# A change to a kernel

A Trainium2 kernel in Tile. Each change is traced through the code before it is run; then its result is given, and at the end why.

## The inputs

From the reference program:

~~~python
D_MODEL = 1024
BATCH = 1
SEQ = 512
DEPTH = 1
EPS = 1e-6
A_HEAD_DIM = 64
A_HEADS_PER_GROUP = 4
A_GROUPS = ((128, 1), (512, 4), (2048, 16))
A_HEADS = A_HEADS_PER_GROUP * len(A_GROUPS)
A_WIDTH = A_HEADS * A_HEAD_DIM
A_OUT = A_HEADS_PER_GROUP * A_HEAD_DIM
A_ROT_DIM = A_HEAD_DIM // 4
A_ROPE_THETA = 500000.0
B_HEADS = 8
B_NOPE = 64
B_ROPE = 32
B_QK = B_NOPE + B_ROPE
B_V = 64
B_Q_RANK = 512
B_KV_RANK = 256
B_ROPE_THETA = 10000.0
B_BLOCK = 128
B_OUT = B_HEADS * B_V
D_FF = 4 * D_MODEL
IN_A = 3 * A_WIDTH
IN_B = B_Q_RANK + B_KV_RANK + B_ROPE
IN_G = 2 * D_MODEL
IN_TOTAL = IN_A + IN_B + IN_G
CHUNK = 64
Q_BLOCK = 128
NEG_BIG = -1e30
EXP_CLIP = 60.0
D_MIX = D_MODEL
N_MIXERS = 4
GROUP_W = D_MIX // N_MIXERS
S5_CH = 16
S5_GROUPS = GROUP_W // S5_CH
S5_STATE = 64
S5_DT_MIN = 1e-3
S5_DT_MAX = 1e-1
HG_HEADS = 4
HG_DH = GROUP_W // HG_HEADS
FOX_HEADS = 4
FOX_DH = GROUP_W // FOX_HEADS
ML_HEADS = 4
ML_DH = GROUP_W // ML_HEADS
ML_CONV = 4
F32 = jnp.float32
def setup_inputs(seed=0):
    out = dict(first_inputs(seed))
    for name, value in second_inputs(seed + 1).items():
        if name != "x":
            out[name + "_2"] = value
    return out
def setup_inputs(seed=0):
    import zlib
    import numpy as np
    out = dict(_drawn_inputs(seed))
    spreads = {}
    factors = {'b_gate': 7.981,
     's5_lambda_re_2': 64.0,
     's5_c_re_2': 2.726,
     'mix_gain_2': 5.301,
     'ln_mix_pre_2': 3.481,
     'ln_mix_post_2': 4.694,
     'ln_ffn_pre_2': 4.369,
     'ln_ffn_post_2': 22.994,
     's5_b_re_2': 2.791,
     's5_b_im_2': 2.947,
     's5_c_im_2': 5.696}
    for name, (base, spread) in spreads.items():
        noise = np.random.default_rng([zlib.crc32(name.encode()), seed]).standard_normal(out[name].shape)
        drawn = base * np.exp(spread * noise) if base else spread * noise
        out[name] = jnp.asarray(drawn.astype(out[name].dtype))
    for name, factor in factors.items():
        out[name] = (out[name] * factor).astype(out[name].dtype)
    return out
~~~

## The kernel

This version passes the check below. Parts that the changes do not touch are left out, as marked.

~~~python
import math
from contextlib import ExitStack, contextmanager
import numpy as np
import concourse.bass as bass
import concourse.tile as tile
from concourse import mybir
from concourse._compat import with_exitstack
F32 = mybir.dt.float32
F32R = mybir.dt.float32r
BF16 = mybir.dt.bfloat16
U32 = mybir.dt.uint32
I32 = mybir.dt.int32
AF = mybir.ActivationFunctionType
OP = mybir.AluOpType
AX = mybir.AxisListType
D = 1024
T = 512
# ... lines 18 to 25 stand in the diff
    u = {}
    qkv = {"q": 0, "k": 768, "v": 1536}
    def rows(k0, n):
        return [128 * (k0 + i) for i in range(n)]
    for g in range(3):
        for nm in ("q", "k", "v"):
# ... lines 32 to 41 left out
    for p in range(4):
        u["uq", p] = ("mla_w_uq", rows(0, 4), heads((2 * p, 2 * p + 1), 96, 0, 64))
        u["uk", p] = ("mla_w_ukv", rows(0, 2), heads((2 * p, 2 * p + 1), 128, 0, 64))
    for m in range(16):
        u["G", m] = ("w_in", rows(0, 8), list(range(3104 + 128 * m, 3232 + 128 * m)))
    for q in range(2):
# ... lines 48 to 60 stand in the diff
    for nm, c0 in (("hi", 768), ("hg", 1024), ("fv", 1792), ("mv", 2564), ("mo", 2820)):
        c = list(range(c0, c0 + 256))
        if nm == "hi":
# ... lines 64 to 77 stand in the diff
_o = 0
for _k, (_w, _r, _c) in UNITS.items():
    UOFF[_k] = _o
    _o += 128 * len(_r) * len(_c)
WTOTAL = _o
# ... lines 83 to 94 stand in the diff
    inv = f(theta) ** (-(np.arange(half, dtype=f) * f(2.0) / f(rot)))
    ang = tok.astype(f)[:, None] * inv[None, :].astype(f)
    c, s = np.cos(ang).astype(f), np.sin(ang).astype(f)
    return np.concatenate([c, c, -s, s], axis=1)
def _consts():
# ... lines 100 to 110 left out
    ms = [np.where(o, 0.0, NEG) for o in ok]
# ... lines 112 to 128 left out
def _hmasks():
    s = np.arange(128)[:, None] % 64
    t = np.arange(64)[None, :]
    m = [s == t]
    for L in (1, 2, 4, 8, 16, 32):
        m.append((s // (2 * L) == t // (2 * L)) & ((s // L) % 2 == 0) & ((t // L) % 2 == 1))
    return np.concatenate(m, 1).astype(np.uint32)
def pack(inp):
    inp = {k: np.asarray(v) for k, v in inp.items()}
    inp = {k: (v[0] if k.endswith("_2") else v) for k, v in inp.items()}
    wp = np.empty(WTOTAL, np.float32)
    for k, (w, r, c) in UNITS.items():
# ... lines 141 to 144 left out
        cs = slice(c0, c0 + len(c)) if c == list(range(c0, c0 + len(c))) else c
        blk = np.stack([a[i:i + 128][:, cs] for i in r], 1)
        wp[o:o + n] = blk.reshape(-1)
    pv = np.zeros((128, NPV), np.float32)
# ... lines 149 to 154 stand in the diff
        o, n = P2OFF[k]
        p2[0:a.shape[0], o:o + n] = a.reshape(a.shape[0], n)
    def gn(a):
        return a.reshape((8, 2) + a.shape[1:]).transpose((1, 2, 0) + tuple(range(3, a.ndim + 1))).reshape(
# ... lines 159 to 163 left out
    put("bim", gn(inp["s5_b_im_2"]))
    put("cre", gn(inp["s5_c_re_2"].transpose(0, 2, 1)))
    put("cim", gn(inp["s5_c_im_2"].transpose(0, 2, 1)))
    put("d", np.ascontiguousarray(inp["s5_d_2"].reshape(8, 32).T))
# ... lines 168 to 184 stand in the diff
    psum = ctx.enter_context(tc.tile_pool(name="ps", bufs=1, space=bass.MemoryType.PSUM))
    dram = ctx.enter_context(tc.tile_pool(name="scr", bufs=1, space=bass.MemoryType.DRAM))
    class CTX:
        pass
    @contextmanager
    def phase(name, **bufs):
        with ExitStack() as st:
            CTX.bufs = bufs
            for a, n in (("cp", "c"), ("sp", "s"), ("up", "u")):
                setattr(CTX, a, st.enter_context(tc.tile_pool(name=f"{n}_{name}", bufs=1, reuse_waits="tile")))
            yield
    def u(nm="u", dt=F32, tag="u"):
        if tag in GLOBAL:
            return gpool.tile([128, 512], dt, name=nm, tag=tag, bufs=GLOBAL[tag])
        return CTX.up.tile([128, 512], dt, name=nm, tag=tag, bufs=CTX.bufs[tag])
    def acc():
        return psum.tile([128, 512], F32, name="acc", tag="acc", bufs=4)
    def mps():
        return psum.tile([128, 512], F32, name="mps", tag="mps", bufs=2)
    def ops():
        return psum.tile([128, 512], F32, name="ops", tag="ops", bufs=2)
    def small(n, nm="s", bufs=8, p=128):
        return CTX.sp.tile([p, n], F32, name=nm, tag=f"s{nm}", bufs=bufs)
    pv = cp.tile([128, NPV], F32, name="pv")
# ... lines 209 to 211 left out
    cst = cp.tile([128, nr], F32, name="cstt")
# ... lines 213 to 215 left out
    ident, ones, tri = (cv(n) for n in ("ident", "ones", "tri"))
    identb = cp.tile([128, 128], BF16, name="identb")
    def pvc(k, i=0, n=1):
        o, _ = PV[k]
        return pv[:, o + i:o + i + n]
    def wload(keys, pieces=1, between=None, eng=DVE):
        tiles = []
# ... lines 223 to 243 left out
    def ktiles(units, col=0, n=128):
        return [(hi[:, k, col:col + n], lo[:, k, col:col + n]) for hi, lo in units for k in range(hi.shape[1])]
    def wtile(keys, eng=DVE):
        return ktiles([wload([key], eng=eng)[0] for key in keys])
    def wrows(nm, n, eng=DVE):
        return ktiles([wload([(nm, h)], eng=eng)[0] for h in range(len(TMK[n]))], 0, n)
    def mm3(ps, w, x, first, last):
        PE.matmul(ps, lhsT=w[0], rhs=x[0], start=first, stop=False)
        PE.matmul(ps, lhsT=w[0], rhs=x[1], start=False, stop=False)
        PE.matmul(ps, lhsT=w[1], rhs=x[0], start=False, stop=last)
    def split(src, scale=None, tag="u", nm="sp"):
        hi, lo = u(nm + "h", F32R, tag=tag), u(nm + "l", F32R, tag=tag)
# ... lines 256 to 263 left out
        return next(i for i in reversed(nc.cur_bb.bb.instructions) if i.engine == engine)
    ALL = slice(0, T)
    HALF = (slice(0, 256), slice(256, 512))
    def lin(ps, w, xs, ts=ALL, ks=None):
        n = len(xs)
        for k in ks or range(n):
            mm3(ps, w[k], (xs[k][0][:, ts], xs[k][1][:, ts]), k == 0, k == n - 1)
    def lin_fm(xs, keys, eng=DVE):
        ps = acc()
        lin(ps, wtile(keys, eng), xs)
        return ps
    @contextmanager
    def in_order(engine):
        ins = nc.cur_bb.bb.instructions
        mark = ins[-1]
        yield
        start = next(k for k in reversed(range(len(ins))) if ins[k] is mark) + 1
        prev = None
        for i in [i for i in ins[start:] if i.engine == engine]:
            if prev is not None:
                tc.add_manual_dep(i, prev.name, mybir.DependencyInfo(
# ... lines 285 to 301 stand in the diff
            A, B = head[:len(head) // 2], head[len(head) // 2:]
            half = lambda i: (ops if i in spare else acc)()[:, 0:256]
# ... lines 304 to 362 stand in the diff
        def __call__(self, n=1):
            for _ in range(n):
                f = None
                while self.plan:
# ... lines 367 to 375 left out
    def lin_tm(ps, xs, pick, w, c0, n):
        K = len(xs)
        for k in range(K):
            wh, wl = w[k]
            xh, xl = pick(xs[k][0]), pick(xs[k][1])
            mm3(ps, (xh, xl), (wh[:, c0:c0 + n], wl[:, c0:c0 + n]), k == 0, k == K - 1)
    class SumSq:
        def __init__(self):
# ... lines 384 to 390 stand in the diff
                    self.seen = {(h.start, h.stop) for h in HALF}
                    ACT.activation(self.t, src, AF.Square)
                else:
                    for h in HALF:
                        self.add(src[:, h], h, eng)
            elif n not in self.seen:
# ... lines 397 to 403 stand in the diff
                else:
                    (eng or DVE).tensor_tensor(self.t[:, ts], self.t[:, ts], s, op=OP.add)
        def sums(self, picks=None, ts=ALL):
            ps = mps()
# ... lines 408 to 421 left out
    def each(steps):
        for _ in steps:
            pass
    def rsq(dst, src, n, pre=None):
        each(rsq_steps(dst, src, n, pre))
    def rsq_steps(dst, src, n, pre=None):
        m, c = dst.shape
        w = cp.tile([128, 64], F32, name="rsq", tag="rsq", bufs=3)
# ... lines 430 to 439 left out
        for last in (False, False, True):
# ... lines 441 to 453 left out
    def spread(r, n=4):
        ps = mps()
        for i in range(n):
            PE.matmul(ps[:, 128 * i:128 * i + 128], lhsT=r[:, i:i + 1].to_broadcast([128, 128]), rhs=ident,
# ... lines 458 to 550 stand in the diff
        t = small(256, "rope", 2)[0:m]
        t1 = t[:, 0:h * rot].rearrange("p (h r) -> p h r", h=h)
# ... lines 553 to 557 left out
        eng.tensor_tensor(X, t1, t2, op=OP.add)
    def tokpick(j):
        return lambda a: a[:, 128 * j:128 * j + 128]
    def mix1(new):
        H = [u("H", tag="h") for _ in range(KD)]
        ropes = CTX.cp.tile([128, nm_ - nr], F32, name="ropes")
        maskb = CTX.cp.tile([128, 768], BF16, name="maskb")
        def rp(k, i, n):
# ... lines 566 to 572 stand in the diff
                xs.append(split(H[k], pvc("norm_mix_pre", k), tag="xs", nm="x"))
        NZ = 3
        inputs(-1)
        ws = [ktiles([w]) for w in wload([("Bz", m) for m in range(NZ)], 4, inputs)]
# ... lines 577 to 582 left out
        for k in range(KD):
            for m in range(NZ):
                mm3(zp[m], ws[m][k], xs[k], k == 0, k == KD - 1)
        zs, ssz = [], [SumSq(), SumSq()]
        def zsink(m, ps):
# ... lines 588 to 602 stand in the diff
        for c in range(2):
            for j in range(4):
# ... lines 605 to 607 left out
        r2 = small(4, "r2", 1)
# ... lines 609 to 616 left out
        mix = []
        for m in range(8):
# ... lines 619 to 623 left out
            lin(pa, ktiles([ua], 128 * (m % 4)), OA)
            lin(pb, ktiles([ub], 128 * (m % 2)), OB)
            ta, tb = gates[m], gates[8 + m]
            DVE.scalar_tensor_tensor(ta, ta, 1.0, pa, op0=OP.add, op1=OP.mult)
# ... lines 628 to 636 stand in the diff
        scr = dram.tile([3, T, 8], F32, name="scr")
        kpeT = u("kpeT")[0:32]
        QKV = {g: {} for g in range(3)}
        vd = [dram.tile([T, 256], F32, name=f"vd{g}") for g in range(3)]
        def gather_v(g):
            V = QKV[g]["v"] = []
            for b in range(5 if g == 0 else 4):
# ... lines 644 to 649 left out
                if g == 0:
                    lo, hi = max(128 * b - 64, 0), min(128 * b + 64, T)
# ... lines 652 to 762 left out
        st = [small(32, "st", 3) for _ in range(3)]
        stv = [t.rearrange("p (j e) -> p j e", j=4) for t in st]
        pos = {}
        class ItemA:
            def __init__(self, g, j0, e):
                self.g, self.j0, self.e = g, j0, e
                self.step = 2 if g else 1
                self.js = range(j0, j0 + self.step)
                self.nb = len(self.blocks(j0))
                self.W = sum(x[1] for x in self.blocks(j0))
# ... lines 773 to 819 left out
            def out(self):
# ... lines 821 to 823 left out
                po = pos[g, jp].rearrange("p (j h d) -> p j h d", j=2, h=4)
                PTv = self.view(self.PT, self.nb)
                for jj, j in enumerate(self.js):
                    for a in range(2):
                        h = 2 * a + e
                        for b, (c0, w, v) in enumerate(self.blocks(j)):
                            PE.matmul(po[:, j % 2, h], lhsT=PTv[0:w, jj, a, b],
                                      rhs=QKV[g]["v"][v][0:w, 64 * h:64 * h + 64], start=(b == 0),
                                      stop=(b == self.nb - 1))
# ... lines 833 to 839 stand in the diff
                for g in range(3):
                    nc.sync.dma_start(out=s5_[:, o, :, g], in_=scr[g].rearrange(pat, i=4))
# ... lines 842 to 871 left out
            def __init__(self, p, i, e):
                self.p, self.i, self.e = p, i, e
# ... lines 874 to 906 left out
            def end(self, o):
                tp = mps()
                for i in range(4):
                    PE.transpose(tp[:, 128 * i:128 * i + 128], o[:, 128 * i:128 * i + 128], ident)
                OB.append(split(tp, nm="ob", tag="h"))
# ... lines 912 to 969 left out
        fill.plan.extend(gate(m, "g") for m in order[14:16])
# ... lines 971 to 980 stand in the diff
            layer(todo, lambda key: [key], xs, sink, first=0 if g else HEAD, carry=carry)
            lead = 1 if g + 1 < len(sizes) else 0
            layer([x for m in range(n0 + n, n0 + n + lead) for x in tiles(m)], lambda key: [key], xs, sink)
            if g < len(between):
                with ExitStack() as st:
# ... lines 986 to 1005 stand in the diff
        hid = {}
        def sink(key, ps, ts):
            m = key[1]
            if m not in hid:
                hid[m] = u("hidh", F32R, tag="hid"), u("hidl", F32R, tag="hid")
            hi, lo = (t[:, ts] for t in hid[m])
            a = u("relu")[:, ts]
            ACT.activation(a, ps, AF.Relu)
            ACT.activation(hi, a, AF.Square)
# ... lines 1015 to 1028 stand in the diff
        eng.tensor_tensor(t[0], ar, br, op=OP.mult)
        eng.tensor_tensor(t[1], ai, bi, op=OP.mult)
        eng.tensor_tensor(re, t[0], t[1], op=OP.subtract)
        eng.tensor_tensor(t[0], ar, bi, op=OP.mult)
        eng.tensor_tensor(t[1], ai, br, op=OP.mult)
        eng.tensor_tensor(im, t[0], t[1], op=OP.add)
    class S5:
        def scalars(self):
            n5 = P2OFF["gb"][0]
            self.p2 = p2 = CTX.cp.tile([128, n5], F32, name="p2")
# ... lines 1039 to 1189 left out
    def mix2(carry, old, new, s5):
        o2, ow = P2OFF["gb"][0], P2OFF["wglu"][0]
        p2, wglu = CTX.cp.tile([128, ow - o2], F32, name="p2b"), u("wglu")
# ... lines 1193 to 1196 left out
        hm = u("hm", U32)[:, 0:448]
# ... lines 1198 to 1203 left out
        pre = carry[1]
        pre.rows()
        xs, rt, RX = pre.xs, pre.r, pre.R
        first = {}
        def first_sink(key, ps, ts):
            if key not in first:
                first[key] = u(key[0])
            DVE.tensor_tensor(first[key][:, ts], ps, RX[:, ts], op=OP.mult)
        layer([(nm, m) for nm in ("s5u", "hf", "hq") for m in range(2)], lambda key: [key], xs, first_sink,
              first=HEAD, carry=carry)
        rh = CTX.cp.tile([128, 4], F32, name="rh2")
# ... lines 1215 to 1223 stand in the diff
            w, ps = wtile([(nm, m)], eng), acc()
            lin(ps, w, xs, ks=range(0, 4))
            yield
# ... lines 1227 to 1229 left out
        def tm(nm, sink, n=256, eng=DVE):
# ... lines 1231 to 1237 left out
        plan = fill.plan
# ... lines 1239 to 1242 left out
        def two(nm, tag="u"):
# ... lines 1244 to 1316 left out
            DVE.tensor_scalar(hg_, pvc("mix_gain_2", 0, 2), 0.5, None, op0=OP.mult)
# ... lines 1318 to 1365 left out
                end = CTX.sp.tile([128, 4], F32, name="end", tag="end", bufs=3)[:, 0:n]
# ... lines 1367 to 1375 left out
        _, HV = two("hv", "g")
# ... lines 1377 to 1431 left out
            def sink(m, ps):
                z, y = u("cz", tag="g"), u("cy", tag="g")
                DVE.tensor_tensor(z, ps, RX, op=OP.mult)
                cw = lambda i: pc("conv")[:, 4 * (2 * half + m) + i:4 * (2 * half + m) + i + 1]
                ACT.activation(y, z, AF.Copy, scale=cw(3))
                for d in range(1, 4):
                    DVE.scalar_tensor_tensor(y[:, d:T], z[:, 0:T - d], cw(3 - d), y[:, d:T], op0=OP.mult, op1=OP.add)
                ACT.activation(z, y, AF.Tanh, scale=0.5)
                DVE.scalar_tensor_tensor(y, z, 1.0, y, op0=OP.add, op1=OP.mult)
                lst.append(y)
# ... lines 1442 to 1458 left out
            def sink(m, ps):
                for e in range(2):
                    h = 2 * m + e
                    rr = slice(64 * e, 64 * e + 64)
                    t = u("f" + nm, tag="g")
                    POOL.memset(t[64:97], 0.0)
                    DVE.scalar_tensor_tensor(t[0:64], ps[rr], sc, RX[rr], op0=OP.mult, op1=OP.mult)
                    ACT.activation(t[r1:r1 + 1], Frow[32 * h:32 * h + 1], AF.Copy, scale=sg)
                    POOL.memset(t[r2:r2 + 1], 1.0)
                    fqk[nm, h] = t
# ... lines 1469 to 1566 left out
        class Headnorm:
            def __init__(self, O, mul, extra, gi, nm):
                self.O, self.mul, self.extra, self.gi = O, mul, extra, gi
                self.res = [(u(nm + "h", F32R), u(nm + "l", F32R)) for _ in range(2)]
            def part(self, i):
                O = self.O[i]
# ... lines 1573 to 1585 left out
            def end(self, i):
                tp = mps()
                for a in range(2):
                    for j in range(2):
                        PE.transpose(tp[:, 256 * a + 128 * j:256 * a + 128 * j + 128],
                                     self.O[i][:, 256 * j + 128 * a:256 * j + 128 * a + 128], ident)
                for a in range(2):
                    g = pvc("mix_gain_2", self.gi + a)
                    hi, lo = (x[:, HALF[i]] for x in self.res[a])
                    src = tp[:, 256 * a:256 * a + 256]
                    ACT.activation(hi, src, AF.Copy, scale=g)
                    DVE.scalar_tensor_tensor(lo, src, g, hi.bitcast(F32), op0=OP.mult, op1=OP.subtract)
# ... lines 1598 to 1702 left out
        po = [ops(), ops()]
# ... lines 1704 to 1727 left out
        HO, _ = two("ho", "h")
# ... lines 1729 to 1739 left out
        MO, _ = two("mo")
# ... lines 1741 to 1765 left out
        ND = Headnorm(MO, lambda o, i: DVE.scalar_tensor_tensor(o, SOt[i], 1.0, o, op0=OP.add, op1=OP.mult),
                      half, 6, "yd")
# ... lines 1768 to 1787 stand in the diff
            if n == 4:
                ND.part(0)
                ND.part(1)
# ... lines 1791 to 1805 left out
    def ffn2(carry, old, new):
        pre = carry[1]
        pre.rows()
        R = pre.R
        hid, sil = {}, {}
        def sink(key, ps, ts):
            nm, m = key
            if nm == "gate":
                if m not in sil:
                    sil[m] = u("sil")
                a = sil[m][:, ts]
                DVE.tensor_tensor(a, ps, R[:, ts], op=OP.mult)
                ACT.activation(a, a, AF.Silu)
                return
            if m not in hid:
                hid[m] = u("hidh", F32R, tag="g"), u("hidl", F32R, tag="g")
            hi, lo = (t[:, ts] for t in hid[m])
            a = sil[m][:, ts]
# ... lines 1824 to 1833 stand in the diff
    with phase("f1", u=3, hid=14, s5=6):
        carry = ffn1(carry, hd[0], hd[1], s5)
    with phase("m2", u=19):
        carry = mix2(carry, hd[1], hd[2], s5)
    with phase("f2", u=6):
        ffn2(carry, hd[2], out)
def kernel(**inputs):
    import concourse.bacc as bacc
    from concourse.bass_utils import run_bass_kernel_spmd
    arrays = pack(inputs)
# ... lines 1844 to 1852 stand in the diff
~~~

## The check

Each version is built for the chip and then run in the instruction-level simulator with its race detector on. The run must end, and the outputs must be finite and agree with the reference within bounds. A version can fail by a data race, a semaphore race, a deadlock, NaN or inf, wrong values, a read of memory that it has not written, or a refusal by the build. The simulator fills memory that was never written with NaN and refuses most reads of bytes that still belong to an earlier tile. Tile gives a tile its slot at its first write; tiles of one tag take their slots in the order in which the code first writes them, while other ready work may be reordered; a deadlock over slots is found when the kernel is built.

## Change 1, to the kernel above

~~~diff
--- before.py
+++ after.py
@@ -18,8 +18,8 @@
 KD = D // 128
 EPS = 1e-6
 NEG = -1e30
-FF1 = (6, 6, 5, 5, 5, 5)
-FF2 = (8, 8, 6)
+FF1 = (6, 6, 6, 6, 4, 4)
+FF2 = (8, 6, 4, 4)
 TMK = {256: ((0, 4), (4, 4)), 268: ((0, 3), (3, 3), (6, 2)), 288: ((0, 3), (3, 3), (6, 2)),
        384: ((0, 2), (2, 2)), 512: ((0, 2),)}
 def _units():
@@ -48,13 +48,22 @@
         u["oa", q] = ("w_o_a", rows(0, 2), list(range(512 * q, 512 * q + 512)))
     for q in range(4):
         u["ob", q] = ("w_o_b", rows(0, 4), list(range(256 * q, 256 * q + 256)))
-    for m in range(8):
-        u["out", m] = ("w_out", rows(0, 8), list(range(128 * m, 128 * m + 128)))
+    def output(nm, w, ks):
+        for f in range(2):
+            for i in range(0, len(ks), 2):
+                u[nm, f, i // 2] = (w, [128 * k for k in ks[i:i + 2]], list(range(512 * f, 512 * f + 512)))
+    def grouped(nm, w, sizes):
+        for g, n in enumerate(sizes):
+            k0 = sum(sizes[:g])
+            if g + 1 < len(sizes):
+                output((nm, g), w, range(k0, k0 + n))
+            else:
+                for k in range(n):
+                    u[(nm, g), k] = (w, rows(k0 + k, 1), list(range(D)))
+    output("out", "w_out", range(8))
     for m in range(32):
         u["ff1", m] = ("w_ff1", rows(0, 8), list(range(128 * m, 128 * m + 128)))
-    for m in range(8):
-        for g, n in enumerate(FF1):
-            u["ff2", m, g] = ("w_ff2", rows(sum(FF1[:g]), n), list(range(128 * m, 128 * m + 128)))
+    grouped("ff2", "w_ff2", FF1)
     for nm, c0 in (("s5u", 0), ("hq", 256), ("hf", 512), ("fq", 1280), ("fk", 1536), ("mq", 2052), ("mk", 2308)):
         for m in range(2):
             u[nm, m] = ("w_in_2", rows(0, 8), list(range(c0 + 128 * m, c0 + 128 * m + 128)))
@@ -64,14 +73,11 @@
             c += list(range(2048, 2052)) + list(range(3076, 3084))
         for h, (k0, n) in enumerate(TMK[len(c)]):
             u[nm, h] = ("w_in_2", rows(k0, n), c)
-    for m in range(8):
-        u["out2", m] = ("w_out_2", rows(0, 4) + rows(6, 2) + rows(4, 2), list(range(128 * m, 128 * m + 128)))
+    output("out2", "w_out_2", (0, 1, 2, 3, 6, 7, 4, 5))
     for m in range(22):
         u["gate", m] = ("w_ffn_gate_2", rows(0, 8), list(range(128 * m, 128 * m + 128)))
         u["up", m] = ("w_ffn_up_2", rows(0, 8), list(range(128 * m, 128 * m + 128)))
-    for m in range(8):
-        for g, n in enumerate(FF2):
-            u["down", m, g] = ("w_ffn_down_2", rows(sum(FF2[:g]), n), list(range(128 * m, 128 * m + 128)))
+    grouped("down", "w_ffn_down_2", FF2)
     return u
 UNITS = _units()
 UOFF = {}
@@ -83,12 +89,12 @@
 PV = {}
 _n = 0
 for _k, _c in (("norm_mix_pre", 8), ("b_gate", 16), ("mla_q_norm", 4), ("mla_kv_norm", 2),
-               ("norm_mix_post", 8), ("norm_mlp_pre", 8), ("norm_mlp_post", 8),
-               ("mix_gain_2", 8), ("ln_mix_pre_2", 8), ("ln_mix_post_2", 8), ("ln_ffn_pre_2", 8),
-               ("ln_ffn_post_2", 8), ("hgrn_lb_logits_2", 2)):
+               ("norm_mlp_pre", 8), ("mix_gain_2", 8), ("ln_mix_pre_2", 8), ("ln_ffn_pre_2", 8),
+               ("hgrn_lb_logits_2", 2)):
     PV[_k] = (_n, _c)
     _n += _c
 NPV = _n
+GV = ("norm_mix_post", "norm_mlp_post", "ln_mix_post_2", "ln_ffn_post_2")
 def _rope(tok, theta, rot):
     half = rot // 2
     f = np.float32
@@ -149,6 +155,7 @@
     for k, (o, n) in PV.items():
         pv[:, o:o + n] = inp[k].reshape(n, 128).T
     xT = np.ascontiguousarray(inp["x"].reshape(T, KD, 128).transpose(2, 1, 0))
+    gv = np.ascontiguousarray(np.broadcast_to(np.concatenate([inp[k] for k in GV])[None, :], (128, len(GV) * D)))
     cst = np.concatenate([CONSTS[k] for k in COFF], 1)
     p2 = np.zeros((128, NP2), np.float32)
     def put(k, a):
@@ -168,17 +175,14 @@
     put("gb", np.broadcast_to(inp["gate_bias_2"][None, :], (128, 12)))
     put("conv", inp["mlstm_conv_w_2"].reshape(4, 4, 128).transpose(2, 1, 0))
     put("wglu", inp["s5_w_glu_2"].reshape(2, 128, 256).transpose(1, 0, 2))
-    return {"xT": xT, "wp": wp, "pv": pv, "cst": np.ascontiguousarray(cst), "p2": p2, "hm": _hmasks()}
+    return {"xT": xT, "xt": np.ascontiguousarray(inp["x"].reshape(T, D)), "gv": gv, "wp": wp, "pv": pv, "cst": np.ascontiguousarray(cst), "p2": p2, "hm": _hmasks()}
 @with_exitstack
 def program(ctx: ExitStack, tc: tile.TileContext, A, out):
     nc = tc.nc
     PE, ACT, DVE, POOL = nc.tensor, nc.scalar, nc.vector, nc.gpsimd
     GLOBAL = {"xs": 16, "h": 8, "g": 18}
     WB = (3, 5)
-    WEAVE = (12, 3)
-    LAST = 5
-    LASTP = (0, 3, 6)
-    HEAD, TAIL = 6, 3
+    HEAD = 6
     cp = ctx.enter_context(tc.tile_pool(name="cst", bufs=1))
     wpool = ctx.enter_context(tc.tile_pool(name="w", bufs=1))
     gpool = ctx.enter_context(tc.tile_pool(name="glob", bufs=1))
@@ -285,17 +289,17 @@
                     mybir.DependencyClass.NoSync, mybir.DependencyReason.DATA), reason="in order")
             prev = i
     def woven(steps, hooks):
-        with in_order(mybir.EngineType.PE):
-            for i, st in enumerate(steps):
-                st()
-                if i + 1 in hooks:
-                    hooks[i + 1]()
-            for i in sorted(hooks):
-                if i > len(steps):
-                    hooks[i]()
-    def layer(ms, keys, xs, sink, first=0, carry=None, last=0, post=None, nxt=None, ahead=(), late=None):
+        for i, st in enumerate(steps):
+            st()
+            for f in hooks.get(i + 1, ()):
+                f()
+        for i in sorted(hooks):
+            if i > len(steps):
+                for f in hooks[i]:
+                    f()
+    def layer(ms, keys, xs, sink, first=0, carry=None):
         n = len(xs)
-        head, body, tail = ms[:first], ms[first:len(ms) - last], ms[len(ms) - last:]
+        head, body = ms[:first], ms[first:]
         mm = lambda ps, w, k, ts: lambda: mm3(ps, w[k], (xs[k][0][:, ts], xs[k][1][:, ts]), k == 0, k == n - 1)
         if head:
             before, pre = carry
@@ -304,59 +308,50 @@
             spare = (4, 5, 10, 11)
             with in_order(mybir.EngineType.PE):
                 ps, ws = {}, {}
-                def run(ms, h, fresh, steps, hooks):
+                def run(ms, h, fresh, hooks):
                     for m in ms:
                         if fresh:
                             ws[m] = wtile(keys(m))
                         ps[m, h] = half(len(ps))
-                    for i, (k, m) in enumerate(steps):
-                        mm(ps[m, h], ws[m], k, HALF[h])()
-                        if i + 1 in hooks:
-                            hooks[i + 1]()
-                    for i in sorted(hooks):
-                        if i > len(steps):
-                            hooks[i]()
+                    woven([mm(ps[m, h], ws[m], k, HALF[h]) for m in ms for k in range(n)], hooks)
                 def sinks(ms, h):
                     for m in ms:
                         sink(m, ps[m, h], HALF[h])
-                by_k = lambda ms: [(k, m) for k in range(n) for m in ms]
-                by_m = lambda ms: [(k, m) for m in ms for k in range(n)]
-                run(A, 0, True, by_k(A), {22: lambda: before.spread(HALF[1])})
-                if not pre.R:
-                    before.apply(HALF[1], pre)
-                    sinks(A, 0)
-                    run(B, 0, True, by_m(B), {})
-                else:
-                    run(B[:1], 0, True, by_m(B[:1]), {})
-                    before.apply(HALF[1], pre, pre.sums(HALF[0]), WEAVE[1])
-                    run(B[1:], 0, True, by_m(B[1:]), {10: lambda: pre.spread(HALF[0])})
-                sinks(head if pre.R else B, 0)
-                run(B, 1, False, by_k(B), {})
+                rows = lambda h: [lambda: pre.spread(h)] if pre.R else []
+                turns = {18 + 2 * b: [f] for b, f in enumerate(pre.turns(before, 1))}
+                run(A, 0, True, {12: rows(0), **turns})
+                sinks(A, 0)
+                run(B, 0, True, {})
+                sinks(B, 0)
+                run(B, 1, False, {12: rows(1)})
                 if not pre.R:
                     sinks(B, 1)
-                run(A, 1, True, by_m(A), {3: lambda: each(pre.sums(HALF[1])), 13: lambda: pre.spread(HALF[1])}
-                    if pre.R else {})
+                run(A, 1, True, {})
                 sinks(head if pre.R else A, 1)
-        if late is not None:
-            late()
-        for i, m in enumerate(body):
-            if i < len(ahead):
-                ps, w = ahead[i]
-                lin(ps, w, xs, ks=range(n - 2, n))
-            else:
-                ps = lin_fm(xs, keys(m))
-            sink(m, ps, ALL)
-        if tail:
-            ws = {m: wtile(keys(m)) for m in tail}
-            pss = {m: (acc if i < 4 else ops)() for i, m in enumerate(tail)}
-            for m in tail:
-                lin(pss[m][:, HALF[0]], ws[m], xs, HALF[0])
-                sink(m, pss[m][:, HALF[0]], HALF[0])
-            woven([mm(pss[m][:, HALF[1]], ws[m], k, HALF[1]) for m in tail for k in range(n)],
-                  {6: lambda: each(post.sums(HALF[0])), 15: lambda: post.spread(HALF[0])})
-            for m in tail:
-                sink(m, pss[m][:, HALF[1]], HALF[1])
-            post.apply(HALF[0], nxt, post.sums(HALF[1]), WEAVE[0] if nxt else 16)
+        for m in body:
+            sink(m, lin_fm(xs, keys(m)), ALL)
+    def by_token(ps, xs, ws, j, ks, n):
+        t = slice(128 * j, 128 * j + 128)
+        return [lambda k=k: mm3(ps, (xs[k][0][:, t], xs[k][1][:, t]), ws[k], k == 0, k == n - 1) for k in ks]
+    def output(nm, xs, post, nxt, ahead=None, late=None):
+        n = len(xs)
+        post.gains()
+        with in_order(mybir.EngineType.PE):
+            for f in range(2):
+                if f == 0 and ahead is not None:
+                    ws, pss = ahead
+                    late()
+                    ks = range(n - 2, n)
+                else:
+                    ws = ktiles([wload([(nm, f, i)])[0] for i in range(n // 2)], 0, 512)
+                    pss, ks = None, range(n)
+                for j in range(4):
+                    ps = pss[j] if pss else acc()
+                    turn = {3 + b: [t] for b, t in enumerate(nxt.turns(post, 0))} if f and j == 3 else {}
+                    woven(by_token(ps, xs, ws, j, ks, n), turn)
+                    post.sink(j, f, ps)
+                    if f:
+                        post.done(j, nxt)
     class Fill:
         def __init__(self, lag=1):
             self.plan, self.later = [], [None] * lag
@@ -384,7 +379,7 @@
             self.t, self.seen, self.extra = None, set(), {}
         def add(self, src, ts=ALL, eng=None, keep=False):
             if self.t is None:
-                self.t = gpool.tile([128, 512], F32, name="ss", tag="ss", bufs=3)
+                self.t = gpool.tile([128, 512], F32, name="ss", tag="ss", bufs=2)
             n = (ts.start, ts.stop)
             if n == (0, T):
                 if not self.seen:
@@ -397,7 +392,7 @@
                 self.seen.add(n)
                 ACT.activation(self.t[:, ts], src, AF.Square)
             else:
-                s = gpool.tile([128, 256], F32, name="sq", tag="sq", bufs=4)
+                s = gpool.tile([128, 256], F32, name="sq", tag="sq", bufs=2)
                 ACT.activation(s, src, AF.Square)
                 if keep:
                     self.extra.setdefault(ts.start, []).append(s)
@@ -458,93 +453,90 @@
                       start=True, stop=True)
         return ps
     class Post:
-        def __init__(self, gk, old, new, pre=None):
-            self.gk, self.old, self.new, self.pre, self.ss = gk, old, new, pre, SumSq()
-            self.ys = [u("y", tag="h") for _ in range(8)]
-        def sink(self, m, ps, ts, part=None):
-            y = self.ys[m][:, ts]
-            if part is None:
+        def __init__(self, gk, old, new, tag):
+            self.gk, self.old, self.new, self.tag = gk, old, new, tag
+            self.ys = [[u("y", tag="h") for _ in range(2)] for _ in range(4)]
+            small_ = lambda nm, n: cp.tile([128, n], F32, name=nm, tag=nm, bufs=2)
+            self.ms, self.r = small_("mspost", 8), small_("rpost", 4)
+            self.pre = None
+            self.hs = {}
+        def scaled(self, pre):
+            p2 = cp.tile([128, 4], F32, name="rpost2", tag="rpost2", bufs=2)
+            DVE.tensor_tensor(p2, pre, pre, op=OP.mult)
+            self.pre = pre, p2
+        def gains(self):
+            self.g = [u("gain", tag=self.tag) for _ in range(2)]
+            for f in range(2):
+                o = D * GV.index(self.gk) + 512 * f
+                nc.sync.dma_start(out=self.g[f], in_=A["gv"][:, o:o + 512])
+        def part(self, g, j, f, ps):
+            y = self.ys[j][f]
+            if g == 0:
                 ACT.copy(y, ps)
             else:
-                DVE.tensor_tensor(y, ps, part, op=OP.add)
-            self.ss.add(ps if part is None else y, ts, POOL, keep=(m == 7))
-        def sums(self, ts):
-            j0, n = ts.start // 128, (ts.stop - ts.start) // 128
-            self.r = r = cp.tile([128, 4], F32, name="rpost", tag="rpost", bufs=4)[:, 0:n]
-            sums = self.ss.sums(ts=ts)
-            if self.pre is None:
-                yield from rsq_steps(r, sums, D)
+                DVE.tensor_tensor(y, ps, y, op=OP.add)
+        def sink(self, j, f, ps, part=False):
+            y = self.ys[j][f]
+            if part:
+                DVE.tensor_tensor(y, ps, y, op=OP.add)
+            src = y if part else ps
+            square(src, self.ms[:, 2 * j + f:2 * j + f + 1])
+            DVE.tensor_tensor(y, src, self.g[f], op=OP.mult)
+        def load(self, j):
+            self.hs[j] = gpool.tile([128, D], F32, name="hr", tag="hr", bufs=2)
+            nc.sync.dma_start(out=self.hs[j], in_=self.old[128 * j:128 * j + 128])
+        def done(self, j, nxt):
+            self.load(j)
+            if nxt is None:
+                js = {1: (0, 1), 2: (2,), 3: (3,)}.get(j, ())
             else:
-                p = self.pre[:, j0:j0 + n]
-                q = cp.tile([128, 4], F32, name="rpost2", tag="rpost2", bufs=2)[:, 0:n]
-                DVE.scalar_tensor_tensor(q, p, 1.0 / D, p, op0=OP.mult, op1=OP.mult)
-                yield from rsq_steps(r, sums, D, (p, q))
-        def spread(self, ts):
-            self.R = spread(self.r, 2)[:, 0:256]
-        def apply(self, ts, nxt, steps=(), at=0):
-            ys, hs = [y[:, ts] for y in self.ys], self.residual(ts)
-            todo = []
-            for m in range(10):
-                if m < 8:
-                    todo.append(lambda m=m: DVE.tensor_tensor(ys[m], ys[m], self.R, op=OP.mult))
-                if 1 <= m < 9:
-                    todo.append(lambda m=m: self.add(m - 1, ts, ys[m - 1], hs[m - 1], nxt))
-                if m >= 2 and nxt is not None:
-                    todo.append(lambda m=m: nxt.low(self.ys[m - 2], m - 2, ts))
-            steps = iter(steps)
-            with in_order(mybir.EngineType.DVE):
-                for i, f in enumerate(todo):
-                    f()
-                    if i >= at:
-                        next(steps, None)
-                each(steps)
-            if nxt is not None and ts.start:
-                for m in range(8):
-                    nc.sync.dma_start(out=self.new[:, m, :], in_=self.ys[m])
-        def residual(self, ts):
-            hs = []
-            for m in (0, 4):
-                h = gpool.tile([128, 4, 256], F32, name="hr", tag="hr", bufs=2)
-                nc.sync.dma_start(out=h, in_=self.old[:, m:m + 4, ts])
-                hs += [h[:, i] for i in range(4)]
-            return hs
-        def finish(self, ts):
-            ys, hs = [y[:, ts] for y in self.ys], self.residual(ts)
-            for m in range(8):
-                ACT.activation(ys[m], ys[m], AF.Copy, scale=pvc(self.gk, m))
-            self.spread(ts)
-            R = gpool.tile([128, 256], F32, name="sq", tag="sq", bufs=4)
-            ACT.copy(R, self.R)
-            for m in range(8):
-                eng, r = (POOL, R) if m in LASTP else (DVE, self.R)
-                eng.tensor_tensor(ys[m], ys[m], r, op=OP.mult)
-                eng.tensor_tensor(ys[m], ys[m], hs[m], op=OP.add)
-                nc.sync.dma_start(out=self.new[:, m, ts], in_=ys[m])
-        def add(self, m, ts, y, h, nxt):
-            DVE.scalar_tensor_tensor(y, y, pvc(self.gk, m), h, op0=OP.mult, op1=OP.add)
-            if nxt is not None:
-                nxt.high(self.ys[m], m, ts)
-            else:
-                nc.sync.dma_start(out=self.new[:, m, ts], in_=y)
+                js = {1: (0, 1), 3: (2, 3)}.get(j, ())
+            if js:
+                c = slice(js[0], js[-1] + 1)
+                rsq(self.r[:, c], both(self.ms, c), 1, self.pre and tuple(p[:, c] for p in self.pre))
+            for i in js:
+                for f in range(2):
+                    y = self.ys[i][f]
+                    DVE.scalar_tensor_tensor(y, y, self.r[:, i:i + 1], self.hs[i][:, 512 * f:512 * f + 512],
+                                             op0=OP.mult, op1=OP.add)
+                    if nxt is not None:
+                        square(y, nxt.ms[:, 2 * i + f:2 * i + f + 1])
+                    nc.sync.dma_start(out=self.new[128 * i:128 * i + 128, 512 * f:512 * f + 512], in_=y)
+    def square(src, dst):
+        junk = gpool.tile([128, 512], F32, name="junk", tag="junk", bufs=1)
+        ACT.activation(junk, src, AF.Square, scale=D ** -0.5, accum_out=dst)
+    def both(ms, c):
+        t = cp.tile([128, 4], F32, name="msum", tag="msum", bufs=3)[:, 0:c.stop - c.start]
+        v = ms.rearrange("p (j f) -> p j f", f=2)[:, c]
+        DVE.tensor_tensor(t, v[:, :, 0], v[:, :, 1], op=OP.add)
+        return t
     class Pre:
         def __init__(self, gk):
-            self.gk, self.ss = gk, SumSq()
+            self.gk = gk
             self.xs = [(u("xh", F32R, tag="xs"), u("xl", F32R, tag="xs")) for _ in range(KD)]
+            self.ms = cp.tile([128, 8], F32, name="mspre", tag="mspre", bufs=2)
             self.r = cp.tile([128, 4], F32, name=f"r_{gk}")
             self.R = None
-        def high(self, h, k, ts):
-            ACT.activation(self.xs[k][0][:, ts], h[:, ts], AF.Copy, scale=pvc(self.gk, k))
-            self.ss.add(h[:, ts], ts, POOL, keep=(k >= 7))
-        def low(self, h, k, ts):
-            hi, lo = self.xs[k]
-            DVE.scalar_tensor_tensor(lo[:, ts], h[:, ts], pvc(self.gk, k), hi.bitcast(F32)[:, ts],
-                                     op0=OP.mult, op1=OP.subtract)
+        def turns(self, post, h):
+            def piece(b):
+                tp = mps()
+                for k in (2 * b, 2 * b + 1):
+                    for j in (0, 1):
+                        o = 256 * (k % 2) + 128 * j
+                        PE.transpose(tp[:, o:o + 128], post.ys[2 * h + j][k // 4][:, 128 * (k % 4):128 * (k % 4) + 128],
+                                     ident)
+                for k in (2 * b, 2 * b + 1):
+                    hi, lo = (x[:, HALF[h]] for x in self.xs[k])
+                    src, g = tp[:, 256 * (k % 2):256 * (k % 2) + 256], pvc(self.gk, k)
+                    ACT.activation(hi, src, AF.Copy, scale=g)
+                    DVE.scalar_tensor_tensor(lo, src, g, hi.bitcast(F32), op0=OP.mult, op1=OP.subtract)
+            return [lambda b=b: piece(b) for b in range(4)]
         def rows(self):
             self.R = u("R")
-        def sums(self, ts):
-            yield from rsq_steps(self.r[:, ts.start // 128:ts.stop // 128], self.ss.sums(ts=ts), D)
-        def spread(self, ts):
-            ACT.copy(self.R[:, ts], spread(self.r[:, ts.start // 128:ts.stop // 128], 2)[:, 0:256])
+        def spread(self, h):
+            c = slice(2 * h, 2 * h + 2)
+            rsq(self.r[:, c], both(self.ms, c), 1)
+            ACT.copy(self.R[:, HALF[h]], spread(self.r[:, c], 2)[:, 0:256])
     def rope(X, tab, rot, eng):
         m, h = X.shape[0:2]
         half = rot // 2
@@ -566,7 +558,6 @@
             o = COFF[k][0] - nr + i * n
             return ropes[:, o:o + n]
         xs = []
-        ssx = SumSq()
         def inputs(p):
             for k in range(2 * p + 1, min(2 * p + 3, KD)) if p >= 0 else (0,):
                 nc.sync.dma_start(out=H[k], in_=A["xT"][:, k, :])
@@ -588,15 +579,19 @@
             sc = pvc("mla_q_norm", m) if m < 4 else pvc("mla_kv_norm", m - 4)
             zs.append(split(ps, sc, nm="z", tag="z"))
             ssz[m // 4].add(ps)
+        msx = CTX.cp.tile([128, 8], F32, name="msx")
         with tc.issue_after(last(mybir.EngineType.Activation)):
-            for k in range(KD):
-                ssx.add(H[k])
+            for j in range(4):
+                xj = gpool.tile([128, D], F32, name="hr", tag="hr", bufs=2)
+                nc.sync.dma_start(out=xj, in_=A["xt"][128 * j:128 * j + 128])
+                for f in range(2):
+                    square(xj[:, 512 * f:512 * f + 512], msx[:, 2 * j + f:2 * j + f + 1])
         for m in range(NZ):
             zsink(m, zp[m])
         for m in range(NZ, 6):
             zsink(m, lin_fm(xs, [("Bz", m)]))
         r_tm = CTX.cp.tile([128, 4], F32, name="r_tm")
-        rsq(r_tm, ssx.sums(), D)
+        rsq(r_tm, both(msx, slice(0, 4)), 1)
         RX = u("RX")
         ACT.copy(RX, spread(r_tm))
         zps = mps()
@@ -628,9 +623,9 @@
             DVE.scalar_tensor_tensor(tb, tb, 1.0, pb, op0=OP.add, op1=OP.mult)
             POOL.tensor_tensor(ta, ta, tb, op=OP.add)
             mix.append(split(ta, 0.5, tag="g", nm="mx"))
-        po = Post("norm_mix_post", A["xT"], new)
+        po = Post("norm_mix_post", A["xt"], new, "u")
         pre = Pre("norm_mlp_pre")
-        layer(list(range(8)), lambda m: [("out", m)], mix, po.sink, last=TAIL, post=po, nxt=pre)
+        output("out", mix, po, pre)
         return po, pre
     def mixers1(xs, zs, r_tm, rho, RX, rp, maskb):
         fill = Fill(2)
@@ -833,7 +828,7 @@
                 if e and self.js[-1] % 2:
                     (ACT.copy if jp else DVE.tensor_copy)(OG[g, jp], pos[g, jp])
         def weights_a():
-            half_unit = lambda nm: gpool.tile([128, 256], F32, name=nm, tag="sq", bufs=4)
+            half_unit = lambda nm: gpool.tile([128, 256], F32, name=nm, tag="sq", bufs=2)
             sn, cw = half_unit("sn")[:, 0:192], half_unit("cw")
             s5_ = sn.rearrange("p (o i g e) -> p o i g e", o=2, i=4, g=3)
             for o, pat in enumerate(("(i p) e -> p i e", "(p i) e -> p i e")):
@@ -971,10 +966,9 @@
         while fill.plan:
             fill()
         return gates, OA, OB
-    def groups(sizes, tiles, xs, sink, carry, down, hid, post, nxt, between=()):
+    def groups(sizes, tiles, xs, sink, carry, nm, hid, post, nxt, between=()):
         n0 = 0
         lead = 0
-        part = add_part(post)
         for g, n in enumerate(sizes):
             ms = list(range(n0, n0 + n))
             todo = [x for m in ms[lead:] for x in tiles(m)]
@@ -986,20 +980,34 @@
                     for e in (mybir.EngineType.Pool, mybir.EngineType.DVE, mybir.EngineType.Activation):
                         st.enter_context(tc.issue_after(last(e)))
                     between[g]()
-            final = g == len(sizes) - 1
-            layer(list(range(8)), lambda m: [down(m, g)], [hid[m] for m in ms],
-                  lambda m, ps, ts: part(g, final, m, ps, ts), last=(TAIL if nxt else LAST) if final else 0, post=post, nxt=nxt)
+            hs = [hid[m] for m in ms]
+            if g + 1 < len(sizes):
+                for f in range(2):
+                    ws = ktiles([wload([((nm, g), f, i)])[0] for i in range(n // 2)], 0, 512)
+                    for j in range(4):
+                        ps = acc()
+                        woven(by_token(ps, hs, ws, j, range(n), n), {})
+                        post.part(g, j, f, ps)
+            else:
+                post.gains()
+                wk = [wload([((nm, g), k)])[0] for k in range(n)]
+                ws = [ktiles(wk, 512 * f, 512) for f in range(2)]
+                with in_order(mybir.EngineType.PE):
+                    for j in range(4):
+                        pss = acc(), acc()
+                        steps = [by_token(pss[f], hs, ws[f], j, range(n), n) for f in range(2)]
+                        if nxt is None and j == 3:
+                            woven(steps[0], {})
+                            post.sink(j, 0, pss[0], True)
+                            woven(steps[1], {})
+                            post.sink(j, 1, pss[1], True)
+                        else:
+                            turn = {3 + b: [t] for b, t in enumerate(nxt.turns(post, 0))} if j == 3 else {}
+                            woven([st for pair in zip(*steps) for st in pair], turn)
+                            for f in range(2):
+                                post.sink(j, f, pss[f], True)
+                        post.done(j, nxt)
             n0 += n
-    def add_part(po):
-        def sink(g, last, m, ps, ts):
-            y = po.ys[m][:, ts]
-            if g == 0:
-                ACT.copy(y, ps)
-            elif not last:
-                DVE.tensor_tensor(y, ps, y, op=OP.add)
-            else:
-                po.sink(m, ps, ts, part=y)
-        return sink
     def ffn1(carry, old, new, s5):
         r2 = cp.tile([128, 4], F32, name="r2f")
         pre = carry[1]
@@ -1015,14 +1023,15 @@
             POOL.tensor_tensor(a, a, a, op=OP.mult)
             DVE.tensor_tensor(lo, a, hi.bitcast(F32), op=OP.subtract)
         def stats():
-            DVE.tensor_scalar(r2, pre.ss.sums(), 1.0 / D, EPS, op0=OP.mult, op1=OP.add)
+            DVE.tensor_scalar(r2, both(pre.ms, slice(0, 4)), EPS, None, op0=OP.add)
             DVE.reciprocal(r2, r2)
+            po.scaled(r2)
             s5.scalars()
         maps = [s5.maps(hb) for hb in range(2)]
         step = lambda *ms: lambda: [next(m, None) for m in ms]
-        po = Post("norm_mlp_post", old, new, r2)
+        po = Post("norm_mlp_post", old, new, "hid")
         nxt = Pre("ln_mix_pre_2")
-        groups(FF1, lambda m: [("ff1", m)], pre.xs, sink, carry, lambda m, g: ("ff2", m, g), hid, po, nxt,
+        groups(FF1, lambda m: [("ff1", m)], pre.xs, sink, carry, "ff2", hid, po, nxt,
                [stats, step(maps[0]), step(*maps), step(maps[1]), s5.tables])
         return po, nxt
     def cmul(re, im, ar, ai, br, bi, t, eng=POOL):
@@ -1215,9 +1224,8 @@
         DVE.tensor_scalar(rh, rt, 0.5, None, op0=OP.mult)
         with in_order(mybir.EngineType.PE):
             Y, NC, ahead = mixers2(xs, rt, rh, RX, first, s5, p2, pc, wglu, causal, hm, one256)
-        po, nxt = Post("ln_mix_post_2", old, new), Pre("ln_ffn_pre_2")
-        layer(list(range(8)), lambda m: [("out2", m)], Y, po.sink, ahead=ahead, late=lambda: NC.end(1),
-              last=TAIL, post=po, nxt=nxt)
+        po, nxt = Post("ln_mix_post_2", old, new, "u"), Pre("ln_ffn_pre_2")
+        output("out2", Y, po, nxt, ahead, lambda: NC.end(1))
         return po, nxt
     def mixers2(xs, rt, rh, RX, first, s5, p2, pc, wglu, causal, hm, one256):
         def fm(nm, m, sink, eng=DVE):
@@ -1768,20 +1776,22 @@
         FO, FOj = two("fo", "h")
         NC = Headnorm(FO, None, None, 4, "yc")
         Y = YA + NB.res + ND.res + NC.res
-        ahead = []
-        def out_ahead(m):
-            w, ps = wtile([("out2", m)]), acc()
-            ahead.append((ps, w))
-            for ks in ((0, 1, 2), (3, 4, 5)):
-                lin(ps, w, Y, ks=ks)
-                yield
+        ahead = [], []
+        def out_ahead():
+            ws, pss = ahead
+            ws += ktiles([wload([("out2", 0, i)])[0] for i in range(4)], 0, 512)
+            for j in range(4):
+                pss.append(acc())
+                for ks in ((0, 1, 2), (3, 4, 5)):
+                    woven(by_token(pss[j], Y, ws, j, ks, 8), {})
+                    yield
         items = [(i, h) for i in (0, 1, 3, 2) for h in range(4)]
         P, PT, cpo, cfl = {}, {}, {}, {}
         for n in range(len(items) + 4):
             if n < len(items):
                 c_scores(*items[n], P, cfl)
             elif n == len(items):
-                plan.extend(out_ahead(m) for m in range(4))
+                plan.append(out_ahead())
             fill(1 if n < 4 or n >= len(items) else 0)
             if 3 <= n < len(items) + 3:
                 c_turn(*items[n - 3], P, PT)
@@ -1824,10 +1834,10 @@
             DVE.tensor_tensor(a, a, ps, op=OP.mult)
             ACT.copy(hi, a)
             DVE.tensor_tensor(lo, a, hi.bitcast(F32), op=OP.subtract)
-        po = Post("ln_ffn_post_2", old, new, pre.r)
-        groups(FF2, lambda m: [("gate", m), ("up", m)], pre.xs, sink, carry, lambda m, g: ("down", m, g), hid, po, None)
-        po.finish(HALF[1])
-    hd = [dram.tile([128, KD, T], F32, name=f"hd{i}") for i in range(3)]
+        po = Post("ln_ffn_post_2", old, new, "u")
+        groups(FF2, lambda m: [("gate", m), ("up", m)], pre.xs, sink, carry, "down", hid, po, None,
+               [lambda: po.scaled(pre.r)])
+    hd = [dram.tile([T, D], F32, name=f"hd{i}") for i in range(3)]
     with phase("m1", u=9, z=12):
         carry = mix1(hd[0])
     s5 = S5()
@@ -1844,9 +1854,9 @@
     nc = bacc.Bacc("TRN2", target_bir_lowering=False, num_devices=1)
     aps = {n: nc.dram_tensor(f"in_{n}_dram", a.shape, mybir.dt.from_np(a.dtype), kind="ExternalInput").ap()
            for n, a in arrays.items()}
-    o = nc.dram_tensor("out_0_dram", (128, KD, T), F32, kind="ExternalOutput").ap()
+    o = nc.dram_tensor("out_0_dram", (T, D), F32, kind="ExternalOutput").ap()
     with tile.TileContext(nc, schedule_with_timeline_sim=True) as tc:
         program(tc, aps, o)
     r = run_bass_kernel_spmd(nc, [{f"in_{n}_dram": a for n, a in arrays.items()}], core_ids=[0])
     got = r.results[0]["out_0_dram"]
-    return np.ascontiguousarray(got.transpose(2, 1, 0).reshape(1, T, D))
+    return np.ascontiguousarray(got.reshape(1, T, D))
~~~

### Trace

1. Inventory, in diff order.
- FF1 becomes (6,6,6,6,4,4), FF2 (8,6,4,4). Units "out", "out2", "ff2" and "down" become two row blocks by 512 columns, or one row block by 1024 for the last group.
- PV loses the four post-norm gains; inputs `gv` and `xt` appear.
- TAIL, LAST, LASTP and WEAVE go; `woven` takes lists of hooks and no longer orders PE.
- `layer` loses its tail; its head runs `pre.turns(before, 1)` on `mps`.
- `by_token` and `output` are new: `acc` banks hold [tokens, 512 features].
- Tag `ss` goes 3→2 and `sq` 4→2; `junk` is 1. `Post` has 4×2 `ys` in "h", `gain` in "u" or "hid", `hr` as [128,1024], and small tiles `mspost`, `rpost`; `mspre` is in `Pre` and `msum` in `both`.
- `Pre` transposes and then splits; mix1 takes its statistic from `xt`.
- `groups`, `ffn1`, `ffn2`, `mix2` and `out_ahead` follow. `hd` and the output become [T, D].

2. Unit keys and sums. FF1: 6·4+4·2 = 32; FF2: 8+6+4+4 = 22, matching `range(32)` and `range(22)`. `output((nm, g), w, ...)` writes key `(("ff2", g), f, i//2)`; the kernel asks `((nm, g), f, i)` for `i in range(n // 2)`. All sizes are even: 8→4, 6→3, 4→2. The last group writes `((nm, g), k)` and reads `((nm, g), k)`. Every unit carries 1024 columns per partition (2·512 or 1·1024), as 8·128 did. The body of `wload` is left out; `ktiles` slices `hi[:, k, col:col + n]`, and with `hi.shape[1]` = 1 and col 0 or 512 it stays inside 1024.

3. Row order of out2: `(0, 1, 2, 3, 6, 7, 4, 5)` against the old rows 0-3, 6-7, 4-5. Y is `YA + NB.res + ND.res + NC.res`, unchanged. Same pairing.

4. Arithmetic of `by_token`: lhsT is `xs[k][:, t]` (128 features × 128 tokens), rhs is [128, 512], out [128 tokens, 512 features] fp32 = 2048 B, one bank. k=0 starts and k=n-1 stops. In the ahead path the ks are (0,1,2), (3,4,5), then `range(6, 8)`: one start per bank. Could a second start clear a partial sum? The Trainium skill's PSUM page says a starting matmul clears bits over its whole bank. Each j has its own `acc` tile, and `mps` transposes sit in other banks, so no open group is touched.

5. PSUM slots: acc 4, mps 2, ops 2 = 8 banks. `out_ahead` takes four `acc` tiles, as four generators did. In the last group each j takes two; j=2 reuses j=0's after `post.sink`. Head: indices 0-2 acc, 3 acc, 4 and 5 ops; then 6-8 acc, 9 acc, 10 and 11 ops. Index 6 needs index 0 released, and `sinks(A, 0)` precedes it; 9 needs 3, released by `sinks(B, 0)`. With `pre.R` set, six halves stay open until `sinks(head, 1)`: four acc plus two ops, which fits exactly.

6. Weight slots. `WB = (3, 5)` presumably gives five split pairs; the lines are left out. The most held together is four (`range(4)` in out_ahead, `n // 2` = 4 for n = 8, `wk` n = 4), the count the old ahead code held too. For f=1 the splits that find no free slot wait on f=0's matmuls, earlier in PE order.

7. Does `turns` read finished rows? `turns(post, 0)` reads `ys[0]` and `ys[1]`; its hooks run at j=3, steps 3-6 of 8 (of 2·4 = 8 in the last group). `done(1)` rewrote both tiles earlier. `turns(before, 1)` reads `ys[2]` and `ys[3]`, finished by `done(3)`. In the head the hooks are 18, 20, 22, 24 of 24 steps, while only HALF[0] is being read; the first HALF[1] read is `run(B, 1, ...)`. The block is `ys[..][k // 4][:, 128 * (k % 4)...]`, so feature 128k lands in xs[k]; offset 256·(k%2)+128·j fills 512 columns. Output is fp32, and the evacuations read one PSUM operand each.

8. Tag "h": 8 slots, 8 `ys`. In ffn1 the old `ys` are read last by the head turns and by the stores to `new`; the new ones are first written in `part(0, ...)`, later. In mix2, FO is read by `NC.end(1)`, and `late()` comes before the first sink. The order holds.

9. Gains. In f1 they take 2 of 14 "hid" slots when only the last group's 8 are live. Peak before that is (6+1)·2 = 14. In f2 "u" = 6: R and `sil` are done with by then. FF2's 8+1 gives 18 "g" tiles against 18. In m2, `post.gains()` comes before `late()`: can it starve NC.res? If all of Y is in "u" that is 16, plus 2 gains = 18 of 19. NC.res is allocated at construction and only `end(1)` is late, so its first write is likely earlier; the calls to `end(0)` are left out. `wglu`, RX and MO have their readers before this point. In m1 ("u" = 9) RX's readers precede `output`.

10. `hr`: two slots. `done(0)` and `done(1)` load two, both consumed in `done(1)`; then 2 and 3. With nxt None the js are (0,1), (2,), (3,): all four are covered. For nxt None and j = 3 the first branch is taken, so `nxt.turns` is never called on None.

11. Statistics. `square` scales by D^-0.5, so the accumulator output is sum/D; column 2j+f is unique, and `both` adds the pair. The skill's ScalarE activation tables page describes the accumulator output as summing along the free dim. rsq then takes n=1. With pre, the old pair was (p, p²/D) on sum; the new one is (p, p²) on sum/D: the same product. Is `pre` set in time? `po.scaled(r2)` runs in `stats` at g=0, and ffn2's at g=0 after both `pre.spread` calls wrote `pre.r`. The new `r2` adds EPS only, right for means.

12. Order of gain and norm: `square(src)` reads before `y = src * g`, then `y*r + h`. With part=True, `y = ps + y` precedes both. This equals the post norm plus residual. `Pre` takes the square of the updated y. ACT and DVE both read one bank in `sink`; Tile orders such a same-bank pair of two engines within one tile.

13. Reduced tags: `sq` still holds `sn` and `cw` together (2 of 2); the `keep=True` callers are gone. `ss`: `ssz` needs two and `ssx` is removed. Space: −2 KiB ss, −2 KiB sq, +2 KiB junk, pv −128 B, plus small tiles: no growth worth a sum.

14. Names: `ahead = [], []` is unpacked as `ws, pss`; `+=` on the local `ws` mutates the list in place. If the plan drains as before, with eight yields as before, `pss` has four. `gv` offset D·index+512f ends at 4096. Output [T, D] agrees with the final reshape. Removed PV names have no printed reader left.

15. Weighing. No fault was reached. The riskiest access is the transposed read of `ys` across the phase boundary, closed by `done(3)` before the head's hooks and by HALF[1] first being read in `run(B, 1, ...)`. What remains is slot pressure from the early gains in m2, which the count 18 of 19 allows. The forecast is a pass.

Verdict before the run: it passes the check (chance of passing: 80 in 100).

### Result

The version passed the check. It also gave the right result on a Trainium2 chip.

## Why change 1 passed

A near version read memory that it had not written, or went out of bounds:

~~~text
RuntimeError: Attempt to read data for sbuf tensor sil_11161 (id: 1438) accessed memory that's potentially conflicting with
  - ydl_10117 (line 203, id: 1262)
  - ych_10122 (line 203, id: 1267)
~~~

From that version to this one:

~~~diff
--- before.py
+++ after.py
@@ -325,7 +325,8 @@
                 sinks(B, 0)
                 run(B, 1, False, {12: rows(1)})
-                sinks(B, 1)
+                if not pre.R:
+                    sinks(B, 1)
                 run(A, 1, True, {})
-                sinks(A, 1)
+                sinks(head if pre.R else A, 1)
         for m in body:
             sink(m, lin_fm(xs, keys(m)), ALL)
~~~

The easiest place to break is the order of the head's second-half sinks in `ffn2`. `HEAD` is 6 and each m gives `[("gate", m), ("up", m)]`, so A is gate 0, up 0, gate 1 and B is up 1, gate 2, up 2. The sink for an up key reads `sil[m][:, ts]`, which, ahead of that read, only the gate key of the same m writes for that half.

Up 1 stands in B and gate 1 in A. For HALF[0], `sinks(A, 0)` comes before `sinks(B, 0)`. For HALF[1] the matmuls run B first. The near version then called `sinks(B, 1)` at once, so up 1 read the second half of `sil[1]` before gate 1 had written it.

The message fits: a read of `sil_11161` met bytes of `ydl_10117` and `ych_10122`, Headnorm result tiles of the phase before. It does not name the m or the half; m = 1, HALF[1] follows from the code.

Here `if not pre.R:` skips that call and `sinks(head if pre.R else A, 1)` runs gate 0, up 0, gate 1, up 1, gate 2, up 2. The six open halves are indices 6 to 11: four `acc` and two `ops`, which fits. In `ffn1`, where `pre.R` is None, each sink is independent. The deciding rule, write before read, comes from the code and the message.

The trace in hindsight. The forecast was right. No step states a falsehood that bears on the result. The reasons are incomplete: no step follows `sil` from its gate sink to its up sink, though step 5 reaches the deciding call, "six halves stay open until `sinks(head, 1)`", and checks it only for PSUM slots. Its count of four `acc` plus two `ops` holds. Step 15 names the transposed read of `ys` as riskiest, while the near version broke on the sink order.

Step 6 rests on a guess about `WB`. Step 9 rests on unseen calls to `end(0)` and on where `YA` lives. Step 14 assumes that the plan drains its eight yields. The pass settles these doubts for the built program: the weight slots, the gains in "u" and the four `ahead` banks all sufficed.

To carry over. When a head is split into two groups and the second token half runs them in reverse order, list the keys in each group and check that a sink which reads another key's result, here up reading `sil` from gate, still follows the sink that writes that half.
